# A change to a kernel

A Trainium2 kernel in Tile. Each change is traced through the code before it is run; then its result is given, and at the end why.

## The reference

~~~python
import jax, jax.numpy as jnp
from jax import lax
import numpy as np
D_MODEL = 1024
BATCH = 1
SEQ = 512
DEPTH = 1
CONV_WIDTH = D_MODEL
CONV_K = 3
RET_HEADS = 4
RET_QK_DIM = D_MODEL // RET_HEADS
RET_V_DIM = 2 * RET_QK_DIM
RET_QK = RET_HEADS * RET_QK_DIM
RET_V = RET_HEADS * RET_V_DIM
CHUNK = 128
ROPE_BASE = 10000.0
D_FF = -(-8 * D_MODEL // (3 * 256)) * 256
EPS = 1e-6
IN_SIZES = (CONV_WIDTH, CONV_WIDTH, CONV_WIDTH, RET_QK, RET_QK, RET_V, RET_V, D_MODEL, D_MODEL)
N_IN = sum(IN_SIZES)
kernel_name = "hybrid_shortconv_retention_gated_block"
def rmsnorm(x, g):
    xf = x.astype(jnp.float32)
    y = xf * lax.rsqrt(jnp.mean(xf * xf, axis=-1, keepdims=True) + EPS)
    return (y * g.astype(jnp.float32)).astype(x.dtype)
def rotary(t):
    s, d = t.shape[1], t.shape[-1]
    pos = jnp.arange(s, dtype=jnp.float32)
    freqs = ROPE_BASE ** (-jnp.arange(0, d, 2, dtype=jnp.float32) / d)
    ang = pos[:, None] * freqs[None, :]
    cos = jnp.cos(ang)[None, :, None, :]
    sin = jnp.sin(ang)[None, :, None, :]
    t1, t2 = t[..., : d // 2], t[..., d // 2:]
    return jnp.concatenate([t1 * cos - t2 * sin, t1 * sin + t2 * cos], axis=-1)
def retention_chunkwise(q, k, v, log_gamma, strict):
    b, h, s, dk = q.shape
    dv = v.shape[-1]
    n_chunks = s // CHUNK
    def chunks(t):
        return jnp.moveaxis(t.reshape(b, h, n_chunks, CHUNK, t.shape[-1]), 2, 0)
    idx = jnp.arange(CHUNK, dtype=jnp.float32)
    diff = idx[:, None] - idx[None, :]
    mask = (diff > 0) if strict else (diff >= 0)
    lg = log_gamma[:, None, None]
    intra_decay = jnp.where(mask[None], jnp.exp(jnp.maximum(diff, 0.0)[None] * lg), 0.0)
    xi = jnp.exp((idx + 1.0)[None, :] * log_gamma[:, None])[..., None]
    zeta = jnp.exp((CHUNK - 1.0 - idx)[None, :] * log_gamma[:, None])[..., None]
    chunk_decay = jnp.exp(CHUNK * log_gamma)[:, None, None]
    def step(state, qkv):
        qc, kc, vc = qkv
        scores = jnp.einsum('bhcd,bhmd->bhcm', qc, kc) * intra_decay
        inner = jnp.einsum('bhcm,bhme->bhce', scores, vc)
        cross = jnp.einsum('bhcd,bhde->bhce', qc, state) * xi
        state = chunk_decay * state + jnp.einsum('bhcd,bhce->bhde', kc * zeta, vc)
        return state, inner + cross
    state0 = jnp.zeros((b, h, dk, dv), jnp.float32)
    _, out = lax.scan(step, state0, (chunks(q), chunks(k), chunks(v)))
    return jnp.moveaxis(out, 0, 2).reshape(b, h, s, dv)
def setup_inputs(seed: int = 0) -> dict:
    key = jax.random.key(seed)
    ks = jax.random.split(key, 16)
    f32 = jnp.float32
    def normal(k, shape, scale):
        return jax.random.normal(k, shape, f32) * scale
    def gain(k, shape):
        return 1.0 + 0.05 * jax.random.normal(k, shape, f32)
    base_logit = jnp.log(2.0 ** (5.0 + jnp.arange(RET_HEADS, dtype=f32)) - 1.0)
    return {
        "x": jax.random.normal(ks[0], (BATCH, SEQ, D_MODEL), f32),
        "g_mix": gain(ks[1], (DEPTH, D_MODEL)),
        "w_in": normal(ks[2], (DEPTH, D_MODEL, N_IN), D_MODEL ** -0.5),
        "w_conv": normal(ks[3], (DEPTH, CONV_K, CONV_WIDTH), CONV_K ** -0.5),
        "dec_f": base_logit[None] + 0.01 * jax.random.normal(ks[4], (DEPTH, RET_HEADS), f32),
        "dec_b": base_logit[None] + 0.01 * jax.random.normal(ks[5], (DEPTH, RET_HEADS), f32),
        "g_ret": gain(ks[6], (DEPTH, RET_V)),
        "w_a_out": normal(ks[7], (DEPTH, CONV_WIDTH, D_MODEL), CONV_WIDTH ** -0.5),
        "w_r_out": normal(ks[8], (DEPTH, RET_V, D_MODEL), RET_V ** -0.5),
        "w_o": normal(ks[9], (DEPTH, D_MODEL, D_MODEL), D_MODEL ** -0.5),
        "g_ffn": gain(ks[10], (DEPTH, D_MODEL)),
        "w_ff_gate": normal(ks[11], (DEPTH, D_MODEL, D_FF), D_MODEL ** -0.5),
        "w_ff_up": normal(ks[12], (DEPTH, D_MODEL, D_FF), D_MODEL ** -0.5),
        "w_ff_down": normal(ks[13], (DEPTH, D_FF, D_MODEL), D_FF ** -0.5),
        "g_final": gain(ks[14], (D_MODEL,)),
    }
def reference(x, g_mix, w_in, w_conv, dec_f, dec_b, g_ret, w_a_out, w_r_out, w_o,
              g_ffn, w_ff_gate, w_ff_up, w_ff_down, g_final):
    b, s, _ = x.shape
    dt = x.dtype
    split_points = [int(p) for p in np.cumsum(IN_SIZES)[:-1]]
    for l in range(DEPTH):
        h = rmsnorm(x, g_mix[l])
        proj = h @ w_in[l]
        xc, gb, gc, q, k, v, g_sw, gate_a, gate_r = jnp.split(proj, split_points, axis=-1)
        u = gc * xc
        u_pad = jnp.pad(u, ((0, 0), (CONV_K // 2, CONV_K // 2), (0, 0)))
        conv = u_pad[:, 0:s] * w_conv[l, 0]
        for tap in range(1, CONV_K):
            conv = conv + u_pad[:, tap:tap + s] * w_conv[l, tap]
        y_a = (gb * conv) @ w_a_out[l]
        qf = rotary(q.reshape(b, s, RET_HEADS, RET_QK_DIM).astype(jnp.float32)) * (RET_QK_DIM ** -0.5)
        kf = rotary(k.reshape(b, s, RET_HEADS, RET_QK_DIM).astype(jnp.float32))
        vf = v.reshape(b, s, RET_HEADS, RET_V_DIM).astype(jnp.float32)
        qf, kf, vf = (jnp.transpose(t, (0, 2, 1, 3)) for t in (qf, kf, vf))
        lg_f = jax.nn.log_sigmoid(dec_f[l].astype(jnp.float32))
        lg_b = jax.nn.log_sigmoid(dec_b[l].astype(jnp.float32))
        ret_f = retention_chunkwise(qf, kf, vf, lg_f, strict=False)
        ret_b = jnp.flip(retention_chunkwise(jnp.flip(qf, 2), jnp.flip(kf, 2), jnp.flip(vf, 2),
                                             lg_b, strict=True), 2)
        ret = ret_f + ret_b
        mu = jnp.mean(ret, axis=-1, keepdims=True)
        var = jnp.mean(jnp.square(ret - mu), axis=-1, keepdims=True)
        ret = (ret - mu) * lax.rsqrt(var + EPS)
        ret = jnp.transpose(ret, (0, 2, 1, 3)).reshape(b, s, RET_V) * g_ret[l].astype(jnp.float32)
        y_r = (ret.astype(dt) * jax.nn.silu(g_sw)) @ w_r_out[l]
        merged = jax.nn.sigmoid(gate_a) * y_a + jax.nn.sigmoid(gate_r) * y_r
        x = x + merged @ w_o[l]
        h2 = rmsnorm(x, g_ffn[l])
        x = x + (jax.nn.silu(h2 @ w_ff_gate[l]) * (h2 @ w_ff_up[l])) @ w_ff_down[l]
    return rmsnorm(x, g_final)
_drawn_inputs = setup_inputs
def setup_inputs(seed=0):
    import zlib
    import numpy as np
    out = dict(_drawn_inputs(seed))
    spreads = {}
    factors = {'g_ret': 3.725}
    for name, (base, spread) in spreads.items():
        noise = np.random.default_rng([zlib.crc32(name.encode()), seed]).standard_normal(out[name].shape)
        drawn = base * np.exp(spread * noise) if base else spread * noise
        out[name] = __import__('jax').numpy.asarray(drawn.astype(out[name].dtype))
    for name, factor in factors.items():
        out[name] = (out[name] * factor).astype(out[name].dtype)
    return out
~~~

## The kernel

This version passes the check below. Parts that the changes do not touch are left out, as marked.

~~~python
from contextlib import ExitStack
import numpy as np
import concourse.bacc as bacc
import concourse.bass as bass
import concourse.tile as tile
from concourse import mybir
from concourse._compat import with_exitstack
from concourse.bass_utils import run_bass_kernel_spmd
from concourse.masks import make_identity
F32 = mybir.dt.float32
F32R = mybir.dt.float32r
AF = mybir.ActivationFunctionType
ALU = mybir.AluOpType
P = 128
D = 1024
S = 512
KD = D // P
NB = S // P
HEADS = 4
QK = 256
VD = 512
FF = 2816
NFB = FF // P
EPS = 1e-6
C_XC, C_GB, C_GC, C_Q, C_K, C_V, C_G, C_GA, C_GR = (
    0, 1024, 2048, 3072, 4096, 5120, 7168, 9216, 10240)
O_GMIX, O_GFFN, O_GRET, O_CONV, N_COLS = 0, 8, 16, 32, 56
CH = 2048
QH = CH // 2
NQ = NFB // 2
FF_PARTS = ((0, 3), (3, 4), (7, 4))
WARM = 8
AHEAD = 2
LEAD = 4
EARLY = 3
WIDTH = {"w": 512, "x": 256, "a": 512, "f": 256, "d": 512}
FORMS = ("b11", "t1", "t2", "b21", "t3", "t4", "b22")
NEEDS = {"b11": "b11", "b21": "b21", "t1": "b12", "t2": "b22"}
FIRST_PRODUCTS = ((0, "b11"), (0, "b21"), (1, "b11"), (1, "b21"), (2, "b11"))
def beside(q):
    if q == 0:
        return (2, "b21"), (3, "b11")
    if q < 5:
        return None, ((q + 6) // 2, "b21" if q % 2 else "b11")
    return (q, "b21"), (q + 1, "b11") if q + 1 < NQ else None
def plan():
    out = []
    def a(name, col):
        out.append(("c", name, 0, 8, col, 256))
    def b(name, row, nk, col, nc):
        out.append(("c", name, row, nk, col, nc))
    def quad(c0, c1):
        for name in FORMS:
            for u in (0, 2):
                out.append(("q", ("w", c0, c1), name, u, 2))
    for h in range(EARLY):
        for r in (0, 512):
            b("w_in", r, 4, (C_Q + h * QK, C_K + h * QK), 512)
    for h in range(HEADS):
        quad(C_V + h * VD, C_G + h * VD)
        if h >= EARLY:
            a("w_in", C_Q + h * QK)
            a("w_in", C_K + h * QK)
    for c in (0, 512):
        quad(C_GA + c, C_GR + c)
    for c0, c1 in ((C_XC, C_GC), (C_XC + 256, C_GC + 256), (C_GB, C_GB + 256)):
        for name in FORMS:
            out.append(("q", ("x", c0, c1), name, 0, 4))
    for s in (2, 3):
        for c in (C_XC, C_GC, C_GB):
            a("w_in", c + s * 256)
    for h in range(HEADS):
        for c in (0, 512):
            b("w_r_out", h * VD, 4, c, 512)
    for name in FORMS:
        for u in (0, 2):
            out.append(("q", ("a",), name, u, 2))
    for r in (0, 512):
        for c in (0, 512):
            b("w_o", r, 4, c, 512)
    def f(q, *names):
        for n in names:
            out.append(("q", ("f", q), n, 0, 4))
    for q, name in FIRST_PRODUCTS:
        f(q, name)
    for q0, n in FF_PARTS:
        for q in range(q0, q0 + n):
            between, behind = beside(q)
            f(q, "t1", "t2")
            if between:
                f(*between)
            f(q, "t3")
            if behind:
                f(*behind)
            f(q, "t4", "b22")
        units = [(name, u) for name in FORMS for u in range(0, n, 2)]
        if q0 + n == NQ:
            i = units.index(("b21", 2))
            units[i:i + 3] = units[i + 1:i + 3] + units[i:i + 1]
        for name, u in units:
            out.append(("q", ("d", q0), name, u, min(2, n - u)))
    return out
PLAN = plan()
BLOCKS = [x for x in PLAN if x[0] == "c"]
SUMMED = (("f", 0), ("f", 1))
def loads():
    out = []
    for i, x in enumerate(PLAN):
        if x[0] == "q":
            _, quad, name, u, nk = x
            need = name if quad in SUMMED else NEEDS.get(name)
            if need:
                out.append((i, quad, need, u, nk * WIDTH[quad[0]]))
    return out + [(len(PLAN), quad, "b12", 0, 4 * WIDTH[quad[0]]) for quad in SUMMED]
LOADS = loads()
QUARTERS = [x for x in LOADS if x[2][0] == "b"]
@with_exitstack
def block_kernel(ctx: ExitStack, tc: tile.TileContext, xT, xtok, wpack, wquad, cols, decs, rot, g_ffn, g_final, out):
    nc = tc.nc
    const = ctx.enter_context(tc.tile_pool(name="const", bufs=1))
    big = ctx.enter_context(tc.tile_pool(name="big", bufs=14))
    wpool = ctx.enter_context(tc.tile_pool(name="wpool", bufs=5))
    tmp = ctx.enter_context(tc.tile_pool(name="tmp", bufs=9))
    small = ctx.enter_context(tc.tile_pool(name="small", bufs=4))
    psum = ctx.enter_context(tc.tile_pool(name="psum", bufs=8, space=bass.MemoryType.PSUM))
    misc = ctx.enter_context(tc.tile_pool(name="misc", bufs=2))
    rawp = ctx.enter_context(tc.tile_pool(name="raw", bufs=10))
    dram = ctx.enter_context(tc.tile_pool(name="dram", bufs=1, space=bass.MemoryType.DRAM))
    def misctile(n, name):
        return misc.tile([P, D + 8], F32, tag="misc", name=name)[:, 0:n]
    def bigtile(dt=F32, n=4):
        return big.tile([P, n, 512], dt, tag="big", name="big", padded_shape=[P, 4, 512])
    def t512(dt=F32):
        return tmp.tile([P, 512], dt, tag="t512", name="t512")
    def bank():
        return psum.tile([P, 512], F32, tag="bank", name="bank")
    def split(src, hi, lo, scale=None, round=None):
        if scale is None:
            first = (round or nc.scalar.copy)(hi, src)
            nc.vector.tensor_tensor(out=lo, in0=src, in1=hi.bitcast(F32), op=ALU.subtract)
        else:
            first = nc.scalar.activation(hi, src, AF.Copy, scale=scale)
            nc.vector.scalar_tensor_tensor(
                out=lo, in0=src, scalar=scale, in1=hi.bitcast(F32),
                op0=ALU.mult, op1=ALU.subtract)
        return first
    def transpose(out, src):
        for b in range(4):
            for q in range(4):
                i = src[32 * b:32 * b + 32].rearrange("p j (i q c) -> p j i q c", q=4, c=32)
                o = out[32 * q:32 * q + 32].rearrange("p i (j b c) -> p j i b c", b=4, c=32)
                nc.vector.transpose(o[:, :, :, b, :], i[:, :, :, q, :])
# ... lines 153 to 156 left out
    def unit(inbig=False):
        if inbig:
            t = bigtile(F32R)
            return t[:, 0:2, :].rearrange("p a b -> p (a b)"), t[:, 2:4, :].rearrange("p a b -> p (a b)")
        hi = wpool.tile([P, QH], F32R, tag="whi", name="whi")
        lo = wpool.tile([P, QH], F32R, tag="wlo", name="wlo")
        return hi, lo
    def prefetch_block(pieces, loads, splits, inbig):
        i = block[0]
        block[0] += 1
        st = [rawtile(), rawtile()]
        units = []
        per = max(1, pieces // 2)
        m = QH // per
        for c, (o, n) in enumerate(((0, 512), (512, 512), (QH, QH)) if pieces > 2 else ((0, QH), (QH, QH))):
            if loads:
                loads(c)
            nc.sync.dma_start(st[o // QH][:, o % QH:o % QH + n], wpack[i][:, o:o + n])
        for half in range(2):
            hi, lo = unit(inbig)
            units.append((hi, lo))
            for c in range(per):
                sl = slice(c * m, (c + 1) * m)
                round = None if made else nc.vector.tensor_copy
                made.append(split(st[half][:, sl], hi[:, sl], lo[:, sl], round=round))
                if splits:
                    splits(half * per + c)
        return units
    raws = {}
    wsum = {(quad, f): dram.tile([P, QH], F32, name=f"{f}{quad[0]}{quad[1]}")
            for quad in SUMMED for f in ("t1", "t2", "t3", "t4")}
    def quarter(quad, name, u=0):
        return wquad[next(i for i, x in enumerate(QUARTERS) if x[1:4] == (quad, name, u))]
    steps = [(quad, f, g, add) for group in (
        (("t1", "b11", 0), ("t3", "b22", 0)), (("t1", "b12", 1), ("t3", "b12", 1)),
        (("t2", "t1", 0),), (("t2", "b22", 1),), (("t4", "t2", 0),), (("t4", "b21", 1),))
        for quad in SUMMED for f, g, add in group]
    def sum_step(behind=None):
        if steps:
            quad, f, g, add = steps.pop(0)
            src = wsum[quad, g] if g[0] == "t" else quarter(quad, g)
            with tc.issue_after(behind.ins):
                if add:
                    nc.gpsimd.dma_start(out=wsum[quad, f], in_=src, accum_op=ALU.add, max_dma_last_dim=4 * CH)
                else:
                    nc.gpsimd.dma_start(wsum[quad, f], src)
    def rawtile():
        return rawp.tile([P, QH], F32, tag="raw", name="raw")
    loaded = [0]
    def load_raws(upto):
        while loaded[0] < len(LOADS) and LOADS[loaded[0]][0] <= upto:
            _, quad, name, u, n = LOADS[loaded[0]]
            t = rawtile()
            src = wsum[quad, name] if name[0] == "t" else quarter(quad, name, u)
            nc.sync.dma_start(t[:, 0:n], src[:, 0:n])
            raws[quad, name, u] = t
            loaded[0] += 1
    def prefetch_form(quad, f, u, nk):
        n = nk * WIDTH[quad[0]]
        if quad in SUMMED:
            here, more = f, None
        else:
            here = {"t1": "b11", "t2": "b11", "t4": "b11", "t3": "b12"}.get(f, f)
            more = {"t1": "b12", "t2": "b22", "t4": "b21", "t3": "b22"}.get(f)
        t = raws[quad, here, u][:, 0:n]
        if more:
            nc.vector.tensor_tensor(out=t, in0=t, in1=raws[quad, more, u][:, 0:n], op=ALU.add)
        hi, lo = unit()
        split(t, hi[:, 0:n], lo[:, 0:n])
        return [(hi, lo)]
    def prefetch(pieces=1, loads=None, splits=None):
# ... lines 228 to 233 left out
        if x[0] == "c":
            units = prefetch_block(pieces, loads, splits, x[1] == "w_o" and x[2] == 512 and x[4] == 512)
        else:
            units = prefetch_form(*x[1:])
        ready.append((x, units))
        return True
    def take():
        if not ready:
            prefetch()
        x, units = ready.pop(0)
        while sum(len(u) for _, u in ready) < AHEAD and prefetch():
            pass
        return x, units
    class Chunk:
        def __init__(self):
            x, self.units = take()
            _, _, _, self.nk, _, self.nc = x
        def w(self, k, c0, n):
            per = self.nk // 2
            hi, lo = self.units[k // per]
            o = (k % per) * self.nc + c0
            return hi[:, o:o + n], lo[:, o:o + n]
    def mm3(ps, left, right, first, last):
        (lh, ll), (rh, rl) = left, right
        nc.tensor.matmul(ps, lh, rh, start=first, stop=False)
        nc.tensor.matmul(ps, lh, rl, start=False, stop=False)
        nc.tensor.matmul(ps, ll, rh, start=False, stop=last)
    def act_pair(tiles, k, sl=slice(0, S)):
        hi, lo = tiles
        return hi[k // 4][:, k % 4, sl], lo[k // 4][:, k % 4, sl]
    def feature_major(rhs, evict, block0=0):
        c = Chunk()
        for m in range(2):
            ps = bank()
            for k in range(8):
                mm3(ps, c.w(k, m * P, P), act_pair(rhs, k), k == 0, k == 7)
            evict(block0 + m, ps)
    def token_major(lhs, row0, chunks, evict, before=None):
# ... lines 272 to 283 left out
    def prod(w, x, ps, start, stop=True):
        (wh, wl), (xh, xl) = w, x
        for s in range(2):
            o = ps[:, s * 256:(s + 1) * 256]
            for k in range(4):
                c = slice(k * 256 + s * P, k * 256 + (s + 1) * P)
                for i, (l, r) in enumerate(((wh, xh), (wh, xl), (wl, xh))):
                    nc.tensor.matmul(o, l[:, c], r[:, k], start=start and s == 0 and k == 0 and i == 0,
                                     stop=stop and k == 3 and i == 2, skip_group_check=True)
    def fm_quad(forms, ev11, ev21, ev22, ev12):
        def w():
            return take()[1][0]
        a, d, b = bank(), bank(), bank()
        prod(w(), forms["a11"], a, True)
        p1 = snap(a)
        prod(w(), forms["s1"], d, True)
        prod(w(), forms["s2"], a, False)
        u2 = snap(a)
        prod(w(), forms["a12"], b, True)
        nc.vector.tensor_tensor(out=p1, in0=b, in1=p1, op=ALU.add)
        ev11(p1)
        prod(w(), forms["s3"], a, False)
        u3 = snap(a)
        nc.vector.tensor_tensor(out=u3, in0=d, in1=u3, op=ALU.subtract)
        ev22(u3)
        prod(w(), forms["a22"], a, False)
        ev21(a)
        prod(w(), forms["s4"], d, False)
        nc.vector.tensor_tensor(out=u2, in0=d, in1=u2, op=ALU.subtract)
        ev12(u2)
    def prod_tm(n, lhs, pss, start, stop=False, evict=None, part=None):
        w = []
        for u in part or range(0, n, 2):
# ... lines 317 to 319 left out
            else:
                w.append((u, x))
                if u + 2 < n:
                    continue
                units = w
            for tt in range(2):
                for u0, (wh, wl) in units:
                    for k in range(u0, min(u0 + 2, n)):
                        c = slice((k - u0) * 512, (k - u0 + 1) * 512)
                        xh, xl = lhs(k, slice(tt * P, (tt + 1) * P))
                        for i, (l, r) in enumerate(((xh, wh), (xh, wl), (xl, wh))):
                            nc.tensor.matmul(pss[tt], l, r[:, c], start=start and k == 0 and i == 0,
                                             stop=stop and k == n - 1 and i == 2, skip_group_check=True)
                if evict:
                    evict(tt)
    def snap(ps):
        t = t512()
        nc.scalar.copy(t, ps)
        return t
    def strassen(n, forms, ev11, ev21, ev22, ev12):
        a, d, b = ([bank(), bank()] for _ in range(3))
        prod_tm(n, forms["a11"], a, True)
        p1 = [snap(x) for x in a]
        prod_tm(n, forms["s1"], d, True)
        prod_tm(n, forms["s2"], a, False)
        u2 = [snap(x) for x in a]
        prod_tm(n, forms["a12"], b, True, True)
        for tt in range(2):
            nc.vector.tensor_tensor(out=p1[tt], in0=b[tt], in1=p1[tt], op=ALU.add)
            ev11(tt, p1[tt])
        prod_tm(n, forms["s3"], a, False)
        u3 = [snap(x) for x in a]
        for tt in range(2):
            nc.vector.tensor_tensor(out=u3[tt], in0=d[tt], in1=u3[tt], op=ALU.subtract)
            ev22(tt, u3[tt])
        prod_tm(n, forms["a22"], a, False, True)
        for tt in range(2):
            ev21(tt, a[tt])
        prod_tm(n, forms["s4"], d, False, True)
        for tt in range(2):
            nc.vector.tensor_tensor(out=u2[tt], in0=d[tt], in1=u2[tt], op=ALU.subtract)
            ev12(tt, u2[tt])
    def of(pair, o=0):
        return lambda k, sl: tuple(t[:, k, sl.start + o:sl.stop + o] for t in pair)
    cols_sb = const.tile([P, N_COLS], F32, name="cols_sb")
    nc.scalar.dma_start(cols_sb, cols)
    ones = const.tile([P, P], F32, name="ones")
    nc.vector.memset(ones, 1.0)
    ones_r = const.tile([P, P], F32R, name="ones_r")
    nc.scalar.copy(ones_r, ones)
    warm = bank()
    for _ in range(WARM):
# ... lines 372 to 376 left out
    def quarters():
        return ([bigtile(F32R), bigtile(F32R)], [bigtile(F32R), bigtile(F32R)])
    xu = quarters()
    xs = [bigtile(), bigtile()]
    def load_x(k, n=1):
        nc.sync.dma_start(xs[k // 4][:, k % 4:k % 4 + n, :], xT[:, k:k + n, :])
    def split_x(k):
        split(xs[k // 4][:, k % 4, :], xu[0][k // 4][:, k % 4, :], xu[1][k // 4][:, k % 4, :],
              gmix[:, k:k + 1])
    def split_two(k):
        split_x(k)
        split_x(k + 1)
    def split_next(k):
        with tc.issue_after(made[0].ins):
            split_x(k)
    prefetch(4, lambda c: load_x(c, 1 + c // 2), split_next)
    prefetch(2, lambda c: load_x(4 + 2 * c, 2), lambda c: split_two(4 + 2 * c))
    rcs = misctile(D, "rcs").rearrange("p (i n) -> p i n", i=2)
    nc.sync.dma_start(rcs, rot)
    ident = const.tile([P, P], F32, name="ident")
    make_identity(nc, ident)
    mhalf = const.tile([P, 8], F32, name="mhalf")
    nc.gpsimd.memset(mhalf, -0.5)
    class SumSq:
        def __init__(self):
            self.acc = None
        def add(self, src):
            sq = t512()
            nc.scalar.activation(sq, src, AF.Square)
            if self.acc is None:
                self.acc = t512()
                nc.vector.tensor_copy(self.acc, sq)
            else:
                nc.vector.tensor_tensor(out=self.acc, in0=self.acc, in1=sq, op=ALU.add)
        def split(self):
            self.hi, self.lo = t512(F32R), t512(F32R)
            split(self.acc, self.hi, self.lo)
        def rstd_tokens(self):
# ... lines 415 to 419 left out
            r = small.tile([P, NB], F32, tag="rtok", name="rtok", bufs=2)
            v = small.tile([P, NB], F32, tag="rtokv", name="rtokv", bufs=2)
            nc.vector.tensor_scalar(
                out=v, in0=ps[:, 0:2 * NB].rearrange("p (n two) -> p n two", two=2)[:, :, 0],
                scalar1=1.0 / D, scalar2=EPS, op0=ALU.mult, op1=ALU.add)
            nc.gpsimd.tensor_tensor(out=r, in0=v, in1=mhalf[:, 0:NB], op=ALU.pow)
            diag = t512()
# ... lines 427 to 430 left out
        def rstd_row(self):
            ps = bank()
            nc.tensor.matmul(ps, ones_r, self.diag[0], start=True, stop=False)
            nc.tensor.matmul(ps, ones_r, self.diag[1], start=False, stop=True)
            return ps
# ... lines 436 to 440 left out
    def decays():
        d = []
        for base, op in ((0, ALU.max), (-384, ALU.min)):
            delta = t512(mybir.dt.int32)
            nc.gpsimd.iota(delta, pattern=[[1, 512]], base=base, channel_multiplier=-1)
            d.append(t512())
            nc.vector.tensor_scalar(out=d[-1], in0=delta, scalar1=0.0, scalar2=None, op0=op)
        for h in range(HEADS):
            f, g = t512(), t512()
            nc.scalar.activation(f, d[0], AF.Exp, scale=lgam[:, h:h + 1])
            nc.scalar.activation(g, d[1], AF.Exp, scale=lgam[:, 4 + h:5 + h])
            nc.vector.tensor_tensor(out=f[:, 0:P], in0=f[:, 0:P], in1=g[:, 384:512], op=ALU.mult)
            store(tabs[h][:, 0:384], g[:, 0:384])
            store(tabs[h][:, 384:896], f)
    def kept(name):
        return dram.tile([P, 4, 512], F32, name=name)
    tabs = [dram.tile([P, 896], F32, name=f"tab{h}") for h in range(HEADS)]
# ... lines 458 to 462 left out
    zd = [[dram.tile([P, n, 4, 256], F32, name=f"z{i}{n}{j}") for i in range(2)]
          for j, n in enumerate((2, 2, 2, 1))]
    def keep(dst, src):
        hi, lo = t512(F32R), t512(F32R)
        split(src, hi, lo)
        for d, t in zip(dst, (hi, lo)):
            store(d, t.bitcast(F32))
    def store(dst, t):
        return nc.gpsimd.dma_start(dst, t)
    rrow = None
    early = []
    for h in range(EARLY):
        pss = [bank() for _ in range(4)]
        for kk in range(8):
# ... lines 477 to 480 left out
            if (h, kk) == (1, 1):
                rrow = snap(ss.rstd_row())
                xg = quarters()
                for k in range(8):
                    xk = xs[k // 4][:, k % 4, :]
                    nc.vector.scalar_tensor_tensor(out=xk, in0=xk, scalar=gmix[:, k:k + 1], in1=rrow,
                                                   op0=ALU.mult, op1=ALU.mult)
                for i in range(2):
                    for k in (0, 2):
                        split(xs[i][:, k:k + 2, :], xg[0][i][:, k:k + 2, :], xg[1][i][:, k:k + 2, :])
            for m in range(4):
                mm3(pss[m], c.w(kk % 4, m * P, P), act_pair(xu, kk), kk == 0, kk == 7)
        t = bigtile()
        for m in range(4):
            nc.scalar.copy(t[:, m, :], pss[m])
        early.append(t)
    def form_tile():
        t = big.tile([P, 2, 4, 256], F32R, tag="big", name="xform", padded_shape=[P, 2, 4, 256])
        return t[:, 0], t[:, 1]
    def sums(a11, a12, a21, a22):
        out = {}
        for name, o, in0, in1, op in (
                ("s1", a22, a21, a22, ALU.subtract), ("s3", a21, a11, a21, ALU.subtract),
                ("s2", a11, a22, a11, ALU.subtract), ("s4", a12, a12, a11, ALU.add)):
            nc.vector.tensor_tensor(out=o, in0=in0, in1=in1, op=op)
            out[name] = form_tile()
            split(o, *out[name])
        return out
    xf = sums(*(xs[i][:, :, o:o + 256] for o in (0, 256) for i in range(2)))
    for n, i, o in (("a11", 0, 0), ("a12", 1, 0), ("a22", 1, 256)):
        xf[n] = tuple(t[i][:, :, o:o + 256] for t in xg)
    xforms = {n: of(t) for n, t in xf.items()}
    dec = const.tile([P, 8], F32, name="dec")
    nc.sync.dma_start(dec, decs)
    lw = const.tile([P, 6, 8], F32, name="lw")
# ... lines 516 to 520 left out
    nc.vector.reciprocal(lw[:, 3], lw[:, 3])
    nc.vector.tensor_tensor(out=lw[:, 2], in0=lw[:, 2], in1=lw[:, 3], op=ALU.mult)
    nc.vector.tensor_tensor(out=lw[:, 3], in0=lw[:, 2], in1=lw[:, 2], op=ALU.mult)
    nc.vector.tensor_scalar(out=lw[:, 4], in0=lw[:, 3], scalar1=1.0 / 19, scalar2=1.0 / 17,
                            op0=ALU.mult, op1=ALU.add)
    for j in range(15, 0, -2):
        nc.vector.tensor_tensor(out=lw[:, 4], in0=lw[:, 4], in1=lw[:, 3], op=ALU.mult)
        nc.vector.tensor_scalar_add(lw[:, 4], lw[:, 4], 1.0 / j)
    nc.vector.scalar_tensor_tensor(out=lw[:, 4], in0=lw[:, 2], scalar=2.0, in1=lw[:, 4],
                                   op0=ALU.mult, op1=ALU.mult)
    lgam = const.tile([P, 8], F32, name="lgam")
    nc.vector.tensor_scalar_min(lgam, dec, 0.0)
    nc.vector.tensor_tensor(out=lgam, in0=lgam, in1=lw[:, 4], op=ALU.subtract)
    nc.vector.tensor_scalar_mul(lgam[:, 4:8], lgam[:, 4:8], -1.0)
    def rotate(h, j, t1, t2, table):
        cos, sin = table[:, 0, :], table[:, 1, :]
        for i, (c1, c2, op) in enumerate(((cos, sin, ALU.subtract), (sin, cos, ALU.add))):
            a, b = t512(), t512()
            nc.vector.tensor_tensor(out=a, in0=t1, in1=c1, op=ALU.mult)
            nc.vector.tensor_tensor(out=b, in0=t2, in1=c2, op=ALU.mult)
            nc.vector.tensor_tensor(out=a, in0=a, in1=b, op=op)
            keep([t[:, 2 * j + i, :] for t in qkd[h]], a)
    rcn = misctile(D, "rcn").rearrange("p (i n) -> p i n", i=2)
    for i in range(2):
        nc.vector.tensor_tensor(out=rcn[:, i, :], in0=rcs[:, i, :], in1=rrow, op=ALU.mult)
    held = [(h, j) for h in range(EARLY) for j in range(2)]
    def turn_one():
        if held:
            h, j = held.pop(0)
            rotate(h, j, early[h][:, 2 * j, :], early[h][:, 2 * j + 1, :], rcn)
    def do_qk(h):
        for j in range(2):
            pss = []
            feature_major(xg, lambda m, ps: pss.append(ps))
            rotate(h, j, *pss, rcs)
    def do_quad(left, right, func, func_left=None):
        def ev_sum(dst, o, f):
            def ev(tt, t):
                if f:
                    nc.scalar.activation(t, t, f)
                last = store(dst[:, o + tt, :], t)
                if tt and not o:
                    sum_step(last)
            return ev
        def ev21(tt, ps):
            t = t512()
            nc.scalar.activation(t, ps, func_left or AF.Copy)
            last = store(left[:, 2 + tt, :], t)
            if tt:
                turn_one()
                sum_step(last)
        strassen(4, xforms, ev_sum(left, 0, func_left), ev21, ev_sum(right, 2, func), ev_sum(right, 0, func))
    decays()
    for h in range(HEADS):
        do_quad(vd[h], sgd[h], AF.Silu)
        if h >= EARLY:
            do_qk(h)
    for j in range(2):
        do_quad(gad[j], grd[j], AF.Sigmoid, AF.Sigmoid)
    while held:
        turn_one()
    def conv(m, b, u, c):
        nc.scalar.activation(c, u[:, 0:512], AF.Copy, scale=wconv[:, 3 * b:3 * b + 1])
        for tap in (1, 2):
            nc.vector.scalar_tensor_tensor(
                out=c, in0=u[:, tap:tap + 512], scalar=wconv[:, 3 * b + tap:3 * b + tap + 1],
                in1=c, op0=ALU.mult, op1=ALU.add)
    def u_tile():
        u = misctile(2 * 514, "u").rearrange("p (m n) -> p m n", m=2)
        nc.vector.memset(u[:, :, 0:1], 0.0)
        nc.vector.memset(u[:, :, 513:514], 0.0)
        return u
    def z_forms(s, z):
        x1, x2 = z[:, :, 0:256], z[:, :, 256:512]
        def put(j, t):
            n = t.shape[1]
            hl = [t512(F32R)[:, 0:256 * n].rearrange("p (f t) -> p f t", f=n) for _ in range(2)]
            split(t, *hl)
            for d, x in zip(zd[j], hl):
                store(d[:, :, s, :], x.bitcast(F32))
        v, w = (t512().rearrange("p (f t) -> p f t", f=2) for _ in range(2))
        put(0, x1)
        for o, a, b, op in ((v[:, 0], x2[:, 0], x2[:, 1], ALU.subtract), (v[:, 1], x1[:, 0], x2[:, 0], ALU.subtract),
                            (w[:, 0], v[:, 0], x1[:, 0], ALU.subtract), (w[:, 1], x1[:, 1], w[:, 0], ALU.add)):
            nc.vector.tensor_tensor(out=o, in0=a, in1=b, op=op)
        put(1, v)
        put(2, w)
        put(3, x2[:, 1:2])
    def do_mix(s):
        us, c = [], bigtile()[:, 0:2, :]
        feature_major(xg, lambda m, ps: us.append(snap(ps)))
        u = u_tile()
        def ev_c(m, ps):
            nc.vector.tensor_tensor(out=u[:, m, 1:513], in0=ps, in1=us[m], op=ALU.mult)
            conv(m, 2 * s + m, u[:, m], c[:, m])
        feature_major(xg, ev_c)
        def ev_b(m, ps):
            nc.vector.tensor_tensor(out=c[:, m], in0=ps, in1=c[:, m], op=ALU.mult)
        feature_major(xg, ev_b)
        z_forms(s, c)
    T1, T2 = slice(0, 256), slice(256, 512)
    def halves(t):
        return t.rearrange("p (m t) -> p m t", m=2)
    def mix_quads():
        c = bigtile().rearrange("p (s m) t -> p s m t", s=2)
        for s in range(2):
            u, got = u_tile(), {}
            def ev21(ps):
                nc.vector.tensor_tensor(out=u[:, :, 257:513], in0=halves(ps), in1=halves(got["c2"]), op=ALU.mult)
            def ev12(t):
                nc.vector.tensor_tensor(out=u[:, :, 1:257], in0=halves(got["x1"]), in1=halves(t), op=ALU.mult)
            fm_quad(xf, lambda t: got.update(x1=t), ev21, lambda t: got.update(c2=t), ev12)
            for m in range(2):
                conv(m, 2 * s + m, u[:, m], c[:, s, m])
        def times(s, t):
            def ev(b):
                o = c[:, s, :, t]
                nc.vector.tensor_tensor(out=o, in0=halves(b), in1=o, op=ALU.mult)
            return ev
        fm_quad(xf, times(0, T1), times(0, T2), times(1, T2), times(1, T1))
        for s in range(2):
            z_forms(s, c[:, s])
    def load(src, dt=F32):
        t = bigtile(dt)
        nc.sync.dma_start(t if dt == F32 else t.bitcast(F32), src)
        return t
    def load_head(h):
        tab = misctile(896, "tab")
        nc.sync.dma_start(tab, tabs[h])
        return [load(t, F32R) for t in qkd[h]], tab, load(vd[h]), load(sgd[h])
    def do_scores(qk, tab):
        p = (bigtile(F32R), bigtile(F32R))
        for mb in range(NB):
            ps = bank()
            for d in range(2):
                sl = slice(mb * P, (mb + 1) * P)
                mm3(ps, (qk[0][:, 2 + d, sl], qk[1][:, 2 + d, sl]), (qk[0][:, d, :], qk[1][:, d, :]),
                    d == 0, d == 1)
            t = t512()
            o = (3 - mb) * P
            nc.vector.scalar_tensor_tensor(out=t, in0=ps, scalar=QK ** -0.5, in1=tab[:, o:o + 512],
                                           op0=ALU.mult, op1=ALU.mult)
            split(t, p[0][:, mb, :], p[1][:, mb, :])
        return p
    def split_v(v):
        vv = (bigtile(F32R), bigtile(F32R))
        for k in (0, 2):
            split(v[:, k:k + 2, :], vv[0][:, k:k + 2, :], vv[1][:, k:k + 2, :])
        return vv
    def do_pv(p, vv, sg):
        for nb in range(NB):
            ps = bank()
            sl = slice(nb * P, (nb + 1) * P)
# ... lines 674 to 676 left out
            st = small.tile([P, 6], F32, tag="bnst", name="bnst")
            mv = small.tile([P, 4], F32, tag="bnmv", name="bnmv")
# ... lines 679 to 683 left out
            nc.vector.scalar_tensor_tensor(out=t, in0=ps, scalar=mv[:, 0:1], in1=t,
                                           op0=ALU.subtract, op1=ALU.mult)
            nc.scalar.activation(t, t, AF.Copy, scale=mv[:, 3:4])
    def do_t(h, t):
        tt = bigtile()
        transpose(tt, t)
        yr = (bigtile(F32R), bigtile(F32R))
        for eb in range(4):
            split(tt[:, eb, :], yr[0][:, eb, :], yr[1][:, eb, :], gret[:, 4 * h + eb:4 * h + eb + 1])
        return [yr[0]], [yr[1]]
    def load_z(groups):
        for j in groups:
            names = (("a11", "a12"), ("s1", "s3"), ("s2", "s4"), ("a22",))[j]
            t = [big.tile([P, 2, 4, 256], F32R, tag="big", name="zform") for _ in names]
            parts = t if len(names) == 2 else [t[0][:, 0:1], t[0][:, 1:2]]
            for x, d in zip(parts, zd[j]):
                nc.gpsimd.dma_start(x.bitcast(F32), d)
            for i, name in enumerate(names):
                zf[name] = of([x[:, i] for x in parts])
    ysum, zf = [], {}
    def do_wr(h, yr):
        if h == 0:
            ysum.extend([bigtile(), bigtile()])
        for half in range(2):
            def ev(nb, ps):
                t = ysum[half][:, nb, :]
                if h == 0:
                    nc.scalar.copy(t, ps)
                else:
                    nc.vector.tensor_tensor(out=t, in0=ps, in1=t, op=ALU.add)
                if h == HEADS - 1:
                    nc.vector.tensor_tensor(out=t, in0=t, in1=sgr[half][:, nb, :], op=ALU.mult)
            token_major(yr, 0, 1, ev)
    mix_quads()
    nxt = load_head(0)
    p = do_scores(nxt[0], nxt[1])
    vv, sg = split_v(nxt[2]), nxt[3]
    do_mix(2)
    yr = None
    for h in range(HEADS):
# ... lines 724 to 735 left out
        if h == 0:
            do_mix(3)
        else:
            if h == HEADS - 1:
# ... lines 740 to 742 left out
    load_z((3,))
    sga = [bigtile(), bigtile()]
    for t, d in zip(sga, gad):
        nc.gpsimd.dma_start(t, d)
    do_wr(HEADS - 1, yr)
    mt = ([], [])
    def merge(half, o):
        def ev(tt, ya):
            t = sga[half][:, o + tt, :]
            nc.vector.tensor_tensor(out=t, in0=ya, in1=t, op=ALU.mult)
            nc.vector.tensor_tensor(out=t, in0=t, in1=ysum[half][:, o + tt, :], op=ALU.add)
        return ev
    def turn(half):
        hi, lo = bigtile(F32R), bigtile(F32R)
        mt[0].append(hi)
        mt[1].append(lo)
        for nb in range(NB):
            ps = bank()
            for k in range(4):
                nc.tensor.transpose(ps[:, k * P:(k + 1) * P], sga[half][:, nb, k * P:(k + 1) * P], ident)
            ps = ps.rearrange("p (k t) -> p k t", k=4)
            sl = slice(nb * P, (nb + 1) * P)
            split(ps, hi[:, :, sl], lo[:, :, sl])
    strassen(4, zf, merge(0, 0), merge(0, 2), merge(1, 2), merge(1, 0))
    turn(0)
    y = [bigtile(), bigtile()]
    for half in range(2):
        nc.sync.dma_start(y[half], xtok[:, :, half * 512:(half + 1) * 512])
    ydr = dram.tile([S, D], F32, name="ydr")
# ... lines 772 to 774 left out
    def ev_o(nb, pss):
        ac = small.tile([P, 6], F32, tag="fin", name="ac")
# ... lines 777 to 782 left out
        nc.vector.tensor_scalar(out=ac[:, 3:4], in0=ac[:, 0:1], scalar1=1.0 / D, scalar2=EPS,
                                op0=ALU.mult, op1=ALU.add)
        nc.vector.scalar_tensor_tensor(out=ac[:, 4:5], in0=ac[:, 1:2], scalar=1.0 / D,
                                       in1=ac[:, 3:4], op0=ALU.mult, op1=ALU.add)
        nc.gpsimd.tensor_tensor(out=ac[:, 5:6], in0=ac[:, 4:5], in1=mhalf[:, 0:1], op=ALU.pow)
        hs = []
        for half in range(2):
            h = t512()
            nc.vector.scalar_tensor_tensor(out=h, in0=y[half][:, nb, :], scalar=ac[:, 5:6],
                                           in1=gb[:, half * 512:(half + 1) * 512], op0=ALU.mult, op1=ALU.mult)
            hs.append(h)
        return hs
    def tr_o(nb, hs):
        th, o = nb // 2, (nb % 2) * P
        if nb % 2 == 0:
            t = bigtile()
            for q in range(2):
                XF[q, th] = form_tile()
# ... lines 801 to 811 left out
    for half in range(2):
# ... lines 813 to 816 left out
        if half == 0:
            turn(1)
            po.append([bank() for _ in range(NB)])
    cs = [Chunk(), Chunk()]
    hs = [None] * NB
    for nb in range(NB):
        for half in range(2):
            for k in range(4):
                mm3(po[half][nb], act_pair(mt, 4 + k, slice(nb * P, (nb + 1) * P)), cs[half].w(k, 0, 512),
                    False, k == 3)
        if nb:
# ... lines 828 to 834 left out
    def act_tiles(names):
        hi, lo = bigtile(F32R), bigtile(F32R)
        for j, n in enumerate(names):
            act[n] = tuple(t[:, 2 * j:2 * j + 2, :].rearrange("p a (b c) -> p (a b) c", c=256) for t in (hi, lo))
        return hi.rearrange("p (f a) (b c) -> p f (a b) c", f=2, c=256), \
            lo.rearrange("p (f a) (b c) -> p f (a b) c", f=2, c=256)
    def gated(q, th, g, u):
        q0, _ = part_of[q]
        i = q - q0
        if not gates.get(q0):
            t = bigtile(F32R)
            gates[q0] = [act_tiles(("a11", "a12")), act_tiles(("s1", "s3")), act_tiles(("s2", "s4"))]
            act["a22"] = tuple(t[:, 2 * j:2 * j + 2, :].rearrange("p a (b c) -> p (a b) c", c=256)
                               for j in range(2))
        s = t512()
        nc.scalar.activation(s, g, AF.Silu)
        nc.vector.tensor_tensor(out=s, in0=u, in1=s, op=ALU.mult)
        def both(j, t):
            split(t.rearrange("p (s t) -> p s t", s=2), *(x[:, :, i, :] for x in gates[q0][j]))
        E, O = slice(0, 256), slice(256, 512)
# ... lines 855 to 858 left out
        gates[q, th] = s
        if (q, 1 - th) not in gates:
            return
        x1, x2 = gates.pop((q, 0)), gates.pop((q, 1))
        v, w = t512(), t512()
        for o, a, b, op in ((v[:, E], x2[:, E], x2[:, O], ALU.subtract), (v[:, O], x1[:, E], x2[:, E], ALU.subtract),
                            (w[:, E], v[:, E], x1[:, E], ALU.subtract), (w[:, O], x1[:, O], w[:, E], ALU.add)):
            nc.vector.tensor_tensor(out=o, in0=a, in1=b, op=op)
        both(1, v)
        both(2, w)
    heads_of = {}
    def first_tokens(q, name):
        _, (w,) = take()
        ps = bank()
        if name == "b11":
            prod(w, XF[0, 0], ps, True)
            heads_of[q] = {"a": ps, "p1": snap(ps)}
        else:
            prod(w, XF[1, 0], ps, True)
            g = heads_of[q]["p1"]
            nc.vector.tensor_tensor(out=g, in0=ps, in1=g, op=ALU.add)
# ... lines 880 to 883 left out
        _, (w,) = take()
# ... lines 885 to 895 left out
        _, (w,) = take()
# ... lines 897 to 901 left out
        _, (w,) = take()
        prod(w, XF[1, 1], a, False)
        gated(q, 1, a, u3)
        _, (w,) = take()
# ... lines 906 to 908 left out
    def add_y(t, nb, half):
        nc.gpsimd.dma_start(out=ydr[nb * P:(nb + 1) * P, half * 512:(half + 1) * 512], in_=t, accum_op=ALU.add)
    def act_forms():
        return {name: of(t) for name, t in act.items()}
    def down(n):
        strassen(n, act_forms(), lambda tt, t: add_y(t, tt, 0), lambda tt, ps: add_y(snap(ps), 2 + tt, 0),
                 lambda tt, t: add_y(t, 2 + tt, 1), lambda tt, t: add_y(t, tt, 1))
    def form(name, o, in0, in1, op):
        nc.vector.tensor_tensor(out=o, in0=in0, in1=in1, op=op)
        XF[name] = form_tile()
        split(o, *XF[name])
# ... lines 920 to 936 left out
    def rows(nb, half):
        return ydr[nb * P:(nb + 1) * P, half * 512:(half + 1) * 512]
# ... lines 939 to 942 left out
    acs = [small.tile([P, 8], F32, tag="fin", name="fin") for _ in range(NB)]
    done = [0] * NB
    def snap_y(ps, nb, half, sign):
        yt = y[half][:, nb, :]
        nc.scalar.activation(yt, ps, AF.Copy, scale=sign)
        nc.gpsimd.dma_start(out=yt, in_=rows(nb, half), accum_op=ALU.add)
    def to_y(ps, nb, half):
        yt, ac, i = y[half][:, nb, :], acs[nb], done[nb]
        add = nc.vector.tensor_tensor(out=yt, in0=ps, in1=yt, op=ALU.add)
        sq = t512()
        square = nc.scalar.activation(sq, yt, AF.Square, accum_out=ac[:, i:i + 1])
        if i == 0:
            nc.gpsimd.tensor_scalar(out=ac[:, 4:5], in0=ac[:, 0:1], scalar1=1.0 / D, scalar2=EPS,
                                    op0=ALU.mult, op1=ALU.add)
        done[nb] += 1
        return add, square
    def rms(nb):
        ac = acs[nb]
        nc.vector.scalar_tensor_tensor(out=ac[:, 5:6], in0=ac[:, 1:2], scalar=1.0 / D,
                                       in1=ac[:, 4:5], op0=ALU.mult, op1=ALU.add)
        nc.gpsimd.tensor_tensor(out=ac[:, 7:8], in0=ac[:, 5:6], in1=mhalf[:, 0:1], op=ALU.pow)
    def gain(nb, half):
        yt = y[half][:, nb, :]
        nc.vector.tensor_tensor(out=yt, in0=yt, in1=gf[:, half * 512:(half + 1) * 512], op=ALU.mult)
    def put(nb):
        for half in (1, 0):
            yt = y[half][:, nb, :]
            if half == 0 and nb < 2:
                nc.scalar.activation(yt, yt, AF.Copy, scale=acs[nb][:, 7:8])
            else:
                nc.vector.scalar_tensor_tensor(out=yt, in0=yt, scalar=acs[nb][:, 7:8],
                                               in1=gf[:, half * 512:(half + 1) * 512],
                                               op0=ALU.mult, op1=ALU.mult)
            nc.sync.dma_start(out[nb * P:(nb + 1) * P, half * 512:(half + 1) * 512], yt)
# ... lines 977 to 979 left out
    for tt in range(2):
# ... lines 981 to 983 left out
    for tt in range(2):
# ... lines 985 to 987 left out
    for tt in range(2):
# ... lines 989 to 991 left out
    for tt in range(2):
        to_y(d[tt], 2 + tt, 1)
    for tt in range(2):
        to_y(b[tt], tt, 0)
    held = []
    def ev(ps, nb, half):
        add, square = to_y(ps, nb, half)
        if held:
            with tc.issue_after(add.ins), tc.issue_after(square.ins):
                put(held.pop())
        else:
            gain(0, 0)
            gain(1, 0)
        rms(nb)
        held.append(nb)
# ... lines 1007 to 1009 left out
def pack_weights(arrays):
    out = np.empty((len(BLOCKS), P, CH), np.float32)
    for i, (_, name, row, nk, col, ncol) in enumerate(BLOCKS):
        cols = [col] if isinstance(col, int) else col
        blk = np.concatenate([arrays[name][row:row + nk * P, c:c + ncol // len(cols)] for c in cols], axis=1)
        out[i] = blk.reshape(nk, P, ncol).transpose(1, 0, 2).reshape(P, CH)
    return out
def pack_quads(w_in, w_a, gate, up, down):
    out = np.zeros((len(QUARTERS), P, QH), np.float32)
    for i, (_, (kind, *q), name, u, n) in enumerate(QUARTERS):
# ... lines 1020 to 1030 left out
def rotation():
    pos = np.arange(S, dtype=np.float32)
    e = -np.arange(0, QK, 2, dtype=np.float32) / np.float32(QK)
    freqs = np.power(np.float64(10000.0), e.astype(np.float64)).astype(np.float32)
    ang = (freqs[:, None] * pos[None, :]).astype(np.float64)
    return np.stack([np.cos(ang), np.sin(ang)], axis=1).astype(np.float32)
def by_partition(v, n):
    return v.reshape(n, P).T
def kernel(**inputs):
# ... lines 1040 to 1058 left out
    args = [nc.dram_tensor(n, v.shape, F32, kind="ExternalInput").ap() for n, v in arrays.items()]
    args.append(nc.dram_tensor("y", (S, D), F32, kind="ExternalOutput").ap())
# ... lines 1061 to 1065 left out
~~~

## The check

Each version is built for the chip and then run in the instruction-level simulator with its race detector on. The run must end, and the outputs must be finite and agree with the reference within bounds. A version can fail by a data race, a semaphore race, a deadlock, NaN or inf, wrong values, a read of memory that it has not written, or a refusal by the build. The simulator fills memory that was never written with NaN and refuses most reads of bytes that still belong to an earlier tile. Tile gives a tile its slot at its first write; tiles of one tag take their slots in the order in which the code first writes them, while other ready work may be reordered; a deadlock over slots is found when the kernel is built. The race detector takes semaphore waits and drains, with what follows from them, as order. Queue order serves between TensorE's matmuls and transposes, except in the row-tile case below; on another engine it does not order a compute instruction's write after an earlier compute instruction's read, whatever the distance. It also counts as data races, when nothing orders them, two engines on one PSUM bank and 32-partition quadrant, reads included; two matmuls from different row tiles of one tiling mode into one bank and quadrant; and two Pool instructions in which different Q7 cores both read or both write the same 16 partitions, the cores being counted from each operand's start partition. A wait on an engine's compute instruction covers its earlier compute instructions. Most reads of SBUF or PSUM bytes last written under another tensor's name are refused, padding included.

## Change 1, to the kernel above

~~~diff
--- before.py
+++ after.py
@@ -63,12 +63,12 @@
             a("w_in", C_K + h * QK)
     for c in (0, 512):
         quad(C_GA + c, C_GR + c)
-    for c0, c1 in ((C_XC, C_GC), (C_XC + 256, C_GC + 256), (C_GB, C_GB + 256)):
+    for c0, c1 in ((C_XC, C_GC), (C_XC + 256, C_GC + 256), (C_GB, C_GB + 256),
+                   (C_XC + 512, C_GC + 512), (C_XC + 768, C_GC + 768)):
         for name in FORMS:
             out.append(("q", ("x", c0, c1), name, 0, 4))
     for s in (2, 3):
-        for c in (C_XC, C_GC, C_GB):
-            a("w_in", c + s * 256)
+        a("w_in", C_GB + s * 256)
     for h in range(HEADS):
         for c in (0, 512):
             b("w_r_out", h * VD, 4, c, 512)
@@ -102,7 +102,8 @@
     return out
 PLAN = plan()
 BLOCKS = [x for x in PLAN if x[0] == "c"]
-SUMMED = (("f", 0), ("f", 1))
+XC = tuple(("x", C_XC + o, C_GC + o) for o in (512, 768))
+SUMMED = (*XC, ("f", 0), ("f", 1))
 def loads():
     out = []
     for i, x in enumerate(PLAN):
@@ -187,10 +188,12 @@
             for quad in SUMMED for f in ("t1", "t2", "t3", "t4")}
     def quarter(quad, name, u=0):
         return wquad[next(i for i, x in enumerate(QUARTERS) if x[1:4] == (quad, name, u))]
-    steps = [(quad, f, g, add) for group in (
-        (("t1", "b11", 0), ("t3", "b22", 0)), (("t1", "b12", 1), ("t3", "b12", 1)),
-        (("t2", "t1", 0),), (("t2", "b22", 1),), (("t4", "t2", 0),), (("t4", "b21", 1),))
-        for quad in SUMMED for f, g, add in group]
+    def sums_of(quads):
+        return [(quad, f, g, add) for group in (
+            (("t1", "b11", 0), ("t3", "b22", 0)), (("t1", "b12", 1), ("t3", "b12", 1)),
+            (("t2", "t1", 0),), (("t2", "b22", 1),), (("t4", "t2", 0),), (("t4", "b21", 1),))
+            for quad in quads for f, g, add in group]
+    steps = sums_of(SUMMED[:2]) + sums_of(SUMMED[2:])
     def sum_step(behind=None):
         if steps:
             quad, f, g, add = steps.pop(0)
@@ -559,7 +562,7 @@
                 if f:
                     nc.scalar.activation(t, t, f)
                 last = store(dst[:, o + tt, :], t)
-                if tt and not o:
+                if tt:
                     sum_step(last)
             return ev
         def ev21(tt, ps):
@@ -606,32 +609,25 @@
         put(1, v)
         put(2, w)
         put(3, x2[:, 1:2])
-    def do_mix(s):
-        us, c = [], bigtile()[:, 0:2, :]
-        feature_major(xg, lambda m, ps: us.append(snap(ps)))
-        u = u_tile()
-        def ev_c(m, ps):
-            nc.vector.tensor_tensor(out=u[:, m, 1:513], in0=ps, in1=us[m], op=ALU.mult)
-            conv(m, 2 * s + m, u[:, m], c[:, m])
-        feature_major(xg, ev_c)
-        def ev_b(m, ps):
-            nc.vector.tensor_tensor(out=c[:, m], in0=ps, in1=c[:, m], op=ALU.mult)
-        feature_major(xg, ev_b)
-        z_forms(s, c)
     T1, T2 = slice(0, 256), slice(256, 512)
     def halves(t):
         return t.rearrange("p (m t) -> p m t", m=2)
+    def xc_quad(s, c):
+        u, got = u_tile(), {}
+        def ev21(ps):
+            nc.vector.tensor_tensor(out=u[:, :, 257:513], in0=halves(ps), in1=halves(got["c2"]), op=ALU.mult)
+        def ev12(t):
+            nc.vector.tensor_tensor(out=u[:, :, 1:257], in0=halves(got["x1"]), in1=halves(t), op=ALU.mult)
+        fm_quad(xf, lambda t: got.update(x1=t), ev21, lambda t: got.update(c2=t), ev12)
+        for m in range(2):
+            conv(m, 2 * s + m, u[:, m], c[:, m])
+    cs = []
     def mix_quads():
-        c = bigtile().rearrange("p (s m) t -> p s m t", s=2)
+        for _ in range(2):
+            cs.append(bigtile().rearrange("p (s m) t -> p s m t", s=2))
+        c = cs[0]
         for s in range(2):
-            u, got = u_tile(), {}
-            def ev21(ps):
-                nc.vector.tensor_tensor(out=u[:, :, 257:513], in0=halves(ps), in1=halves(got["c2"]), op=ALU.mult)
-            def ev12(t):
-                nc.vector.tensor_tensor(out=u[:, :, 1:257], in0=halves(got["x1"]), in1=halves(t), op=ALU.mult)
-            fm_quad(xf, lambda t: got.update(x1=t), ev21, lambda t: got.update(c2=t), ev12)
-            for m in range(2):
-                conv(m, 2 * s + m, u[:, m], c[:, s, m])
+            xc_quad(s, c[:, s])
         def times(s, t):
             def ev(b):
                 o = c[:, s, :, t]
@@ -640,6 +636,14 @@
         fm_quad(xf, times(0, T1), times(0, T2), times(1, T2), times(1, T1))
         for s in range(2):
             z_forms(s, c[:, s])
+        for s in (2, 3):
+            xc_quad(s, cs[1][:, s - 2])
+    def do_mix(s):
+        c = cs[1][:, s - 2]
+        def ev_b(m, ps):
+            nc.vector.tensor_tensor(out=c[:, m], in0=ps, in1=c[:, m], op=ALU.mult)
+        feature_major(xg, ev_b)
+        z_forms(s, c)
     def load(src, dt=F32):
         t = bigtile(dt)
         nc.sync.dma_start(t if dt == F32 else t.bitcast(F32), src)
~~~

### Trace

1. Hunks in order.
- `plan()`: two more "x" quads, at columns 512 and 768 of C_XC/C_GC. Six 256-column blocks become two (C_GB only).
- `SUMMED`: four quads instead of two. This changes LOADS, QUARTERS, the DRAM tiles `wsum`, and `prefetch_form`.
- `steps`: built as the steps of the two XC quads, followed by those of the two "f" quads.
- `ev_sum`: `if tt and not o` becomes `if tt`, so `sum_step` is called more often.
- `do_mix` is reduced to the GB product. `xc_quad` is factored out. The list `cs` holds two big tiles, and `mix_quads` runs four `xc_quad`s.

2. Plan order against consumption. The plan lists XC+0, XC+256, the GB quad, XC+512, XC+768, then the GB blocks for s=2 and s=3. `mix_quads` takes `xc_quad(0)`, `xc_quad(1)`, the `times` quad, `xc_quad(2)`, `xc_quad(3)`. Each calls `take()` seven times in FORMS order: b11 for a11, t1 for s1, t2 for s2, b21 for a12, t3 for s3, t4 for a22, b22 for s4. `do_mix(2)` and `do_mix(3)` each take one Chunk, where they took three before. The orders match.

3. Names and shapes of the new quads. `f"{f}{quad[0]}{quad[1]}"` gives t1x512 and t1x768 beside t1f0 and t1f1, so no two share a name. Each transfer is `4 * WIDTH["x"]` = 1024 = QH elements, so `src[:, 0:n]` stays in bounds. For a summed quad, LOADS uses `need = name`; b11, b21 and b22 become QUARTERS, and b12 is appended at `len(PLAN)`. Thus `quarter(quad, g)` finds all four. The packing in `pack_quads` is partly left out; it iterates over the same QUARTERS entries.

4. Are the summed values the same as the unsummed ones? Unsummed: t1 = b11+b12 in place, t2 adds b22, t4 adds b21, t3 = b12+b22. The steps: t1 copies b11 and adds b12; t3 copies b22 and adds b12; t2 copies t1 and adds b22; t4 copies t2 and adds b21. These are equal, apart from rounding order in t3, which is a commuted sum.

5. `cs` is later rebound by `cs = [Chunk(), Chunk()]` in the same function. Could `do_mix` see chunks? `do_mix(2)` runs after `load_head(0)` and `do_mix(3)` in the h == 0 trip, both ahead of the rebinding. `mix_quads()` fills `cs` before either. This closes.

6. Operands of `xc_quad`. `c` is `cs[1][:, 0]` or `cs[1][:, 1]`, shape [P, 2, 512]; `c[:, m]` is 512 wide for `conv`, and weight index `2*s+m` runs to 7, with 24 convolution columns available (32 to 55). `u[:, :, 257:513]` and `u[:, :, 1:257]` cover 1..512, and the edges are memset. In `ev21` and `ev12` only one input is in PSUM or none (`got` holds SBUF snaps). VectorE is legal there. `ev_b` has one PSUM input and writes SBUF.

7. Slots. `fm_quad` uses three of eight banks. `u_tile` takes misc slots in turn, the earlier ones being released after their conv. For "big": xg 4, cs[1] 1, then head 0's qk 2, v 1, sg 1, p 2, vv 2 total 13 of 14; the s-form tiles (4) have their last reader in `xc_quad(3)`, before `load_head(0)`. cs[1] now lives until `do_mix(3)`, with the head loop's lines 724 to 735 left out, so this one stays open but shows no cycle.

8. Number of steps. Per quad: group 1 has 2, group 2 has 2, then 1+1+1+1, which is 8. The kernel before the change had 2 quads, 16 steps. It called `sum_step` for ev11 (o=0), ev12 (o=0) and ev21, that is 3 per `do_quad`; with 4 + 2 = 6 calls of `do_quad`, 18 calls covered 16 steps. Now there are 4 quads, 32 steps.

9. Number of calls now. Per `do_quad`: ev11, ev22 and ev12 through `ev_sum` with tt = 1, plus ev21 with tt = 1, which is 4. Six `do_quad`s give 24. So 32 − 24 = 8 steps are left in the list.

10. Which ones? Calls 1 to 16 finish both XC quads, the last being (XC768, "t4", "b21") at the end of the fourth `do_quad`. `mix_quads` comes after all six, so its loads of t1 to t4 find written tiles. Calls 17 to 20 (gad quad 0): f0 t1←b11, f0 t3←b22, f1 t1←b11, f1 t3←b22. Calls 21 to 24 (gad quad 1): the four b12 additions. Left over: t2←t1 for f0 and f1, t2+=b22 for both, t4←t2 for both, t4+=b21 for both.

11. Does something else drain them? After `do_quad` the printed lines are `while held: turn_one()`, and `turn_one` only rotates. No other printed line calls `sum_step`. An unseen call with the default `behind=None` would fail at `behind.ins` while `steps` is non-empty, and the previous kernel needed no further call since 18 ≥ 16. A call with a real instruction in the left-out lines cannot be excluded from print, but nothing printed points to one.

12. What reads those tiles? The plan has `f(q, "t1", "t2")` and `f(q, "t3")`, `f(q, "t4", "b22")` for q = 0 and 1. Their LOADS entries have need "t2" and "t4", and `load_raws` executes `src = wsum[quad, name]` with `nc.sync.dma_start(t[:, 0:n], src[:, 0:n])`. `wsum["f",0]["t2"]` has no writer at all: its only ones are the steps (quad, "t2", "t1", 0) and (quad, "t2", "b22", 1), still in the list. The DRAM tile has never been written.

13. Remaining places. At the end `load_raws` may fetch four b12 raws instead of two if `upto` passes `len(PLAN)`; the lines of `prefetch` that decide are left out. The raws would have no reader and their source is the input `wquad`, so no unwritten bytes. The accumulating DMAs on one DRAM tile follow each other with tile-tracked dependencies, which gives the wait on completion that the Trainium skill's DMA page asks for around an accumulate.

14. Weighing. The XC path is sound as printed. The certain fault on every schedule is the shortage of 8 steps: t2 and t4 of ("f", 0) and ("f", 1) are read without a writer. The first form it is expected to take is the read of never-written memory, at the load of f0's t2, ahead of any NaN in an output; a refusal while building for the same read is the lesser alternative.

Verdict before the run: it reads memory that it has not written, or goes out of bounds (chance of passing: 5 in 100).

### Result

The version produced NaN or inf.

~~~text
NonfiniteError: t2f0_90 has 131072 nan elements, 100%
~~~

## Trying a fix

Steps 9, 10 and 12 found it. `t2f0` is `wsum[("f", 0), "t2"]`; its 131072 NaN elements are all of P × QH = 128 × 1024, since both its writers are among the 8 uncalled steps. Eight further calls of `sum_step` must precede its load.

~~~diff
--- before.py
+++ after.py
@@ -601,5 +601,6 @@
             split(t, *hl)
             for d, x in zip(zd[j], hl):
-                store(d[:, :, s, :], x.bitcast(F32))
+                last = store(d[:, :, s, :], x.bitcast(F32))
+            sum_step(last)
         v, w = (t512().rearrange("p (f t) -> p f t", f=2) for _ in range(2))
         put(0, x1)
~~~

`put` runs four times per `z_forms`, and `mix_quads` calls `z_forms` twice, so 24 + 8 = 32 calls issue all 32 steps; those from `do_mix` find an empty list. The two "f" quads are loaded much later in the plan. No new on-chip tile appears, and the failing version already built, so slots should hold. Accuracy or a race behind the NaN remains the risk, with the extra accumulating DMAs ordered by tracked accesses. Chance of passing: 88 in 100.

The patched version passed the check.

The run confirms that nothing else in the kernel fails the check once the eight steps are issued; the patched version was not run on a chip. The patch cures the fault and keeps the whole change; it ties eight summing DMAs to the `z_forms` stores. A drain after the last `do_quad` was another place, untried. "Eight further calls of `sum_step` must precede its load" overstates: three complete t2 of `("f", 0)`, eight the whole list.

## Why change 1 failed

The deciding rule is that a DRAM tile must be written before it is read. It comes from the check, whose simulator fills unwritten memory with NaN; the shortage of steps comes from the code. Before the change, 18 calls of `sum_step` covered 16 steps, so the list was empty before the f loads.

A chip would be harmed too (not run): the code would feed arbitrary DRAM bytes to the FFN matmuls as weight sums.

The trace in hindsight. The cause was found, but the reported form was missed. Steps 8 to 10 decide it and hold, and step 12 names the right tile.

Step 14 is wrong about the form, and so is the verdict: they expect a report of a read of never-written memory, but the run reported the unwritten bytes as NaN. No NaN in an output was reported first.

Step 4 is false in "apart from rounding order in t3": b22+b12 and b12+b22 round identically, so there is no difference.

Step 14's lesser alternative, a refusal while building, did not come: the build went through. Steps 3, 7, 11 and 13 leaned on left-out lines. The result settles step 11's doubt about an unseen drain, and the patched version passed with the slot pressure of step 7.

To carry over. When a change adds work to a list that is popped once per callback, count the entries against the calls made before the first reader, and name the entries left over.
